# A change to a kernel

A Trainium2 kernel in raw Bass for eight cores. Each change is traced through the code before it is run; then its result is given, and at the end why.

## The inputs

From the reference program:

~~~python
D_MODEL = 1024
BATCH = 1
SEQ = 128
DEPTH = 1
DEC_BATCH = 1
DEC_SEQ = 1024
PAST_LEN = 256
GRID_W = 64
CHUNK = 128
EPS = 1e-6
N_DIR = 2
SSD_D_INNER = 1024
SSD_HEADDIM = 64
SSD_HEADS = SSD_D_INNER // SSD_HEADDIM
SSD_GROUPS = 4
SSD_STATE = 64
SSD_CONV = 3
SSD_CONV_CH = SSD_D_INNER + 2 * SSD_GROUPS * SSD_STATE
ML_HEADS = 8
ML_DV = 128
ML_DK = 64
ML_V_WIDTH = ML_HEADS * ML_DV
ML_QK_WIDTH = ML_HEADS * ML_DK
D_FF = 2816
FFN_CONV = 3
IN_SPLITS = (SSD_D_INNER, SSD_CONV_CH, N_DIR * SSD_HEADS, ML_QK_WIDTH, ML_QK_WIDTH, ML_V_WIDTH,
             ML_V_WIDTH, N_DIR * ML_HEADS, N_DIR * ML_HEADS, 2 * D_MODEL)
IN_COLS = sum(IN_SPLITS)
kernel_name = 'hybrid_ssd_mlstm_diffusion_step'
~~~

## The kernel

This version passes the check below. Parts that the changes do not touch are left out, as marked.

~~~python
from contextlib import ExitStack
import numpy as np
import concourse.bass as bass
from concourse import mybir
F32 = mybir.dt.float32
F32R = mybir.dt.float32r
BF16 = mybir.dt.bfloat16
ACT = mybir.ActivationFunctionType
ALU = mybir.AluOpType
AX = mybir.AxisListType
CORES = 8
P = 128
D = 1024
KD = D // P
CTX = 128
LAT = 1024
GRID_W = 64
# ... lines 18 to 20 left out
OWN_L = OWN_R * GRID_W
WIN = OWN_L + 2 * GRID_W
OUTER = LAT - WIN
OWN_C = CTX // CORES
SEL = OWN_C + 2
# ... lines 26 to 28 left out
ALL = T + SEL + EDGE
# ... lines 30 to 32 left out
M = SEL + WIN
# ... lines 34 to 38 left out
NB = 3
AB = ALL // NB
# ... lines 41 to 43 left out
GROUP = 32
MH, DV, DK = 8, 128, 64
# ... lines 46 to 49 left out
FT = FF // P
# ... lines 51 to 63 left out
for _n, _w in (("ident", P), ("le", P), ("gt", P), ("ge", P), ("lt", P), ("ones", P), ("row127", P),
               ("row0", P), ("sign", 1), ("fwd", 1), ("bwd", 1), ("eps", 1), ("half0", 1), ("half1", 1), ("i16", 16),
               ("s8", 2), ("selp", SEL), ("le_sel", SEL), ("ge_sel", SEL), ("lone", 1), ("s36", SEL), ("before", NO), ("after", NO), ("seg_l", SEGS), ("seg_r", SEGS)):
# ... lines 67 to 71 left out
TX, TK, TQ, TZ, TO, TG = 1, 13, 17, 21, 29, 37
TC = TX + 10
NT = 53
SCAN_COLS = ((0, 0, W1), (1, O0, OUTER // 2), (2, O0 + OUTER // 2, OUTER // 2))
# ... lines 76 to 83 left out
RING, OUT_RING, XC_RING, K_RING, V_RING, UP_RING = 4, 3, 3, 3, 3, 4
O_RING = RING
STORED = {"m": 16 * 2, "ssd": 16 * 3, "ml": 16 * 4, "y": 16 * (4 + KD)}
def build(nc, a, o):
    scr = {
# ... lines 89 to 92 left out
        "gate": nc.dram_tensor("scr_gate", [2, P, KD, M], F32).ap(),
        "v": nc.dram_tensor("scr_v", [NA, P, D], F32).ap(),
    }
    with ExitStack() as ctx:
# ... lines 97 to 100 left out
        k["con"] = ctx.enter_context(nc.sbuf_tensor("con", [P, NCON], F32))
# ... lines 102 to 106 left out
        raw = ctx.enter_context(nc.sbuf_tensor("raw", [P, RING, KD, P], F32))
        flat = branch[:, :, :, :].rearrange("p a b c -> p (a b c)")
        early = {"u": flat[:, 0:3 * ALL].rearrange("p (r t) -> p r t", r=3),
                 "out": flat[:, 0:OUT_RING * T].rearrange("p (r t) -> p r t", r=OUT_RING),
                 "stored": [nc.alloc_semaphore(f"stored{i}") for i in range(OUT_RING)],
                 "xc": raw[:, :, :, :].rearrange("p a b c -> p (a b c)")[:, 0:XC_RING * 10 * C].rearrange(
                     "p (r i t) -> p r i t", r=XC_RING, i=10),
                 "xc_in": [nc.alloc_semaphore(f"xc_in{i}") for i in range(XC_RING)]}
        OPEN.clear()
        with ExitStack() as proj:
            cond = proj.enter_context(nc.sbuf_tensor("cond", [P, KD, GROUP], F32))
# ... lines 118 to 124 stand in the diff
        clear_sems(nc)
        ahead = {"raw": raw,
                 "gate": ctx.enter_context(nc.sbuf_tensor("gate_ml", [P, KD, M], F32)),
                 "raw_in": open_sems(nc, *[f"o_raw{i}" for i in range(O_RING)])}
        ahead["gate_in"], = open_sems(nc, "o_gate_ml")
        with ExitStack() as scan:
            ml = {"kc": scan.enter_context(nc.sbuf_tensor("kc", [P, K_RING, 4, C], F32)),
# ... lines 132 to 142 left out
        place = ctx.enter_context(nc.sbuf_tensor("place", [P, NFC], F32))
        up = {n: ctx.enter_context(nc.sbuf_tensor(f"{n}_u", [P, UP_RING, KD, P], dt)) for n, dt in
              (("raw", F32), ("wh", F32R), ("wl", F32R))}
        up["raw_in"] = open_sems(nc, *[f"u_raw{i}" for i in range(UP_RING)])
# ... lines 147 to 153 left out
def const(k, name, rows=slice(0, P), n=None, i=0):
    n = n or (P if CC[name] < 8 * P else 1)
    return k["con"][rows, CC[name] + i:CC[name] + i + n]
class Chain:
    def __init__(self, eng, sem):
        self.eng, self.sem, self.n = eng, sem, 0
# ... lines 160 to 162 left out
    def sync(self):
        self.eng.wait_ge(self.sem, self.n)
# ... lines 165 to 169 left out
    sems = [nc.alloc_semaphore(n) for n in names]
    OPEN.extend(sems)
    return sems
def clear_sems(nc, first=0):
    nc.clear_and_free_semaphores(OPEN[first:])
    nc.all_engine_barrier()
# ... lines 176 to 181 stand in the diff
        for bank, t0, n in cols:
            ins = pe.matmul(acc[:, bank, 0:n], w, act[:, kt, t0:t0 + n],
                            start=(kt == 0 and s), stop=(last_k and e))
    return ins
def ada_unit(pe, acc, cond, w, n):
    for kk in range(2):
        kt = 2 * (n % 4) + kk
        rows = slice(GROUP * (kt % 4), GROUP * (kt % 4 + 1))
        ins = pe.matmul(acc[rows, :], cond[:, kt, :], w[:, 4 * kk:4 * kk + 4, :], start=(kt < 4), stop=(kt >= 4),
                        skip_group_check=True)
    return ins
def ada_sum(pe, k, pmod, line, b):
    for j in range(4):
        ins = pe.matmul(pmod[:, 4 * b + j, :], line[:, j * P:(j + 1) * P], const(k, "s8", n=2), start=True, stop=True)
    return ins
def norm_mix(nc, a, k, cond, uh, ul, raw, raw_in, first, u):
# ... lines 198 to 215 stand in the diff
            "mod_done", "cond_ready", "scl_ready", "xn_ready", "u_ready", "hi_done", "lo_s", "lo_v", "lo_p", "chain_nm")
        x_in = open_sems(nc, *[f"x_in{i}" for i in range(KD)])
        wa_in = open_sems(nc, *[f"wa_in{i}" for i in range(OWN_RING)])
        unit_done, line_ready, cond_zero, ones_ready = open_sems(
            nc, "unit_done", "line_ready", "cond_zero", "ones_ready")
        block = ctx.enter_context(nc.Block())
        UNITS = 16
        LINES = (0, 2, 1, 3)
        HALF = KD // 2
        def unit(j):
            return 4 * LINES[j // 4] + j % 4
        def low_u_done(eng, i):
            if i < HALF:
                eng.wait_ge(lo_s, i + 1)
            elif i % 2:
                eng.wait_ge(lo_p, (i - HALF) // 2 + 1)
            else:
                eng.wait_ge(lo_v, (i - HALF) // 2 + 1)
        def pmod_at(half, i):
            return pmod[:, half, 2 * i:2 * i + 2]
        PART = ((0, slice(0, S0 + SEL)), (1, slice(S0 + SEL, ALL)))
        def low_part(eng, i):
            eng.wait_ge(hi_done, i + 1)
            return eng.tensor_tensor(ul[:, i, :], u[:, i % 3, :], uh[:, i, :].bitcast(F32), ALU.subtract)
        @block.sync
        def _(sp):
            sp.dma_start(craw[:, :, :], a["cond"]).then_inc(cond_in, 16)
            for i in range(KD):
                sp.dma_start(x[:, i, :], a["xT"][:, i, :]).then_inc(x_in[i], 16)
            sp.dma_start(k["con"][:, :], a["consts"]).then_inc(con_in, 16)
            for j in range(UNITS):
                if j >= OWN_RING:
                    sp.wait_ge(unit_done, j - OWN_RING + 1)
# ... lines 249 to 260 stand in the diff
            act.wait_ge(cond_zero, 1)
            act.activation(cond[:, :, 0:2], craw[:, :, :], ACT.Silu).then_inc(cond_ready, 1)
            for i in range(KD):
                act.wait_ge(x_in[i], 16)
                if i >= 3:
                    act.wait_ge(*((ss_done, (i - 3) // 2 + 1) if (i - 3) % 2 else (sq_used, (i - 3) // 2 + 1)))
                act.activation(sq[:, i % 3, :], x[:, i, :], ACT.Square).then_inc(sq_ready, 1)
            act.wait_ge(ss_done, HALF)
            act.wait_ge(con_in, 16)
            act.activation(rstd[:, :].rearrange("p (b n) -> p b n", n=AB), ss, ACT.Ln, bias=const(k, "eps"), scale=1.0 / D).then_inc(log, 1)
            act.wait_ge(log, 1)
            act.activation(rstd[:, :], rstd[:, :], ACT.Exp, scale=-0.5).then_inc(rstd_ready, 1)
            def line_out(b):
# ... lines 274 to 280 stand in the diff
                scaled = i < HALF
                act.wait_ge(u_ready if scaled else xn_ready, i % HALF + 1)
                for s, t in PART:
# ... lines 284 to 301 stand in the diff
            for p in range(HALF):
                pe.wait_ge(sq_used, p + 1)
                for bank in range(NB):
                    m = pe.matmul(ss[:, bank, :], ones[:, :], sq[:, (2 * p + 1) % 3, bank * AB:(bank + 1) * AB],
# ... lines 306 to 338 stand in the diff
            dve.memset(cond[:, :, :], 0.0).then_inc(cond_zero, 1)
            dve.memset(ones[:, :], 1.0).then_inc(ones_ready, 1)
            for p in range(HALF):
                dve.wait_ge(sq_ready, 2 * p + 2)
                pair = sq[:, (2 * p + 1) % 3, :]
                dve.tensor_tensor(pair, pair, sq[:, 2 * p % 3, :], ALU.add).then_inc(sq_used, 1)
            def modulation(half):
                dve.wait_ge(mod_done, 2 * half + 2)
                dve.wait_ge(par_in, 16)
                i0 = HALF * half
                for n0 in (i0, KD + i0):
                    src = pmod[:, half, 2 * n0:2 * (n0 + HALF)].rearrange("p (i s) -> p i s", s=2)
                    link.put(dve.tensor_tensor(k["mod"][:, n0:n0 + HALF, :], src,
                                               spread(col(k, "b_ada", n0, HALF).unsqueeze(2), [P, HALF, 2]), ALU.add))
                link.sync()
                for s in range(2):
                    dve.scalar_tensor_tensor(out=scl[:, i0:i0 + HALF, s], in0=k["mod"][:, KD + i0:KD + i0 + HALF, s],
                                             scalar=1.0, in1=col(k, "norm_mix", i0, HALF), op0=ALU.add,
                                             op1=ALU.mult).then_inc(scl_ready, 1)
                dve.wait_ge(scl_ready, 2 * half + 2)
            def scaled(i):
                if i >= 3:
                    low_u_done(dve, i - 3)
                for s, t in PART:
                    m = dve.scalar_tensor_tensor(out=u[:, i % 3, t], in0=x[:, i, t], scalar=scl[:, i, s:s + 1],
                                                 in1=rstd[:, t], op0=ALU.mult, op1=ALU.mult)
                m.then_inc(u_ready, 1)
            def shifted_low(i):
                dve.wait_ge(hi_done, i + 1)
                for s, t in PART:
                    m = dve.scalar_tensor_tensor(out=ul[:, i, t], in0=u[:, i % 3, t], scalar=k["mod"][:, i, s:s + 1],
                                                 in1=uh[:, i, t].bitcast(F32), op0=ALU.add, op1=ALU.subtract)
                m.then_inc(lo_s, 1)
            def modulated(i):
                dve.wait_ge(xn_ready, i - HALF + 1)
                low_u_done(dve, i - 3)
                for s, t in PART:
                    m = dve.tensor_scalar(u[:, i % 3, t], x[:, i, t], scl[:, i, s:s + 1], k["mod"][:, i, s:s + 1],
                                          ALU.mult, ALU.add)
                m.then_inc(u_ready, 1)
# ... lines 379 to 399 stand in the diff
            pool.wait_ge(rstd_ready, 1)
            for i in range(HALF, KD):
                pool.tensor_tensor(x[:, i, :], x[:, i, :], rstd[:, :], ALU.mult).then_inc(xn_ready, 1)
            for i in range(HALF + 1, KD, 2):
                pool.wait_ge(u_ready, i + 1)
                low_part(pool, i).then_inc(lo_p, 1)
            pool.wait_ge(lo_p, HALF // 2)
def schedule():
# ... lines 408 to 419 stand in the diff
def tile_cols(i):
    if TC <= i < TK:
        return QUERY_COLS
    return MIX_COLS if i >= TQ else SCAN_COLS
V_BLOCKS, V_WIDTH, V_PARTS = 2, 512, 4
def load_v(sp, a, raw, raw_in, m):
    b, p = m // V_PARTS, m % V_PARTS
    n = len(schedule()[0]) + m
    H = KD // V_PARTS
    sp.dma_start(raw[:, n % RING, :, :].rearrange("p a b -> p (a b)"),
                 a["w_in_v"][b][:, p * H:(p + 1) * H, :].rearrange("p k w -> p (k w)")).then_inc(raw_in[n % RING], 16)
# ... lines 431 to 444 stand in the diff
        ML = slice(32, 48)
        SSD = slice(0, 32)
        row = {n: ctx.enter_context(nc.sbuf_tensor("row_" + n, [48, T], F32)) for n in
               ("a", "b", "e", "u", "l", "sp")}
        row["w"] = ctx.enter_context(nc.sbuf_tensor("row_w", [48, OUTER], F32))
        row["x"] = row["g2"] = row["a"]
        row["d"], row["mf"], row["mb"] = row["b"], row["e"], row["u"]
        row["mm"] = row["l"][:, OUTER:T]
        counted = ctx.enter_context(nc.sbuf_tensor("g_counted", [48, OUTER], F32))
# ... lines 454 to 462 left out
        pg = ctx.enter_context(nc.psum_tensor("pg", [P, 512], F32))
        tok = pg[:, 0:NA * 48].rearrange("p (c r) -> p c r", c=NA)
        tok_m = modbank[:, 96:96 + NC * 16].rearrange("p (c r) -> p c r", c=NC)
        GATE_STEPS = {TQ + 1 + n: name for n, name in enumerate(("dt_ig", "dec", "ecum", "end", "dbc", "outer"))}
        G0 = min(GATE_STEPS)
        hi_done, lo_done, tile_done = first["hi"], first["lo"], first["done"]
        evac_done, mod_done, pad_zero, pad_ready, conv_done, ob_ready, chain, counted_in, v_done, v_used = open_sems(
            nc, "evac_done", "mod2_done", "pad_zero", "pad_ready", "conv_done", "ob_ready", "chain_pc", "counted_in",
            "v_done", "v_used")
        unit_done, line_ready = open_sems(nc, "ada_unit", "ada_line")
        chain_rows, ex, u1, ln_in, ln_out, a_exp, rows_done, tok_done, tok_out, ends_done, em_out = open_sems(
            nc, "chain_rows", "g_exp", "g_u1", "g_ln_in", "g_ln_out", "g_aexp", "rows_done", "g_tok_done",
            "g_tok_out", "g_ends_done", "g_em_out")
        block = ctx.enter_context(nc.Block())
        jobs, units = schedule()
# ... lines 478 to 484 stand in the diff
        V0 = NT - TX
        def v_acc(n):
            return acc[(n // 3 + NT) % 2][:, n % 3, :]
# ... lines 488 to 501 stand in the diff
                return
# ... lines 503 to 520 stand in the diff
                    sp.wait_ge(hi_done, j + 1)
                    sp.wait_ge(lo_done, j + 1)
                else:
                    sp.wait_ge(unit_done, j - 15)
                src = a["w_in_ch"][i] if kind == "w" else a["w_ada"][i]
                sp.dma_start(raw[:, n % RING, :, :], src).then_inc(raw_in[n % RING], 16)
            for n in range(VALL):
                sp.wait_ge(hi_done, NT + n - RING + 1)
                sp.wait_ge(lo_done, NT + n - RING + 1)
                load_v(sp, a, raw, raw_in, n)
            sp.wait_ge(hi_done, NT + VALL)
            sp.wait_ge(lo_done, NT + VALL)
# ... lines 533 to 541 left out
        def arrived(eng, job):
            n = slot[job] if job in slot else len(jobs) + job[1] - NT
            eng.wait_ge(raw_in[n % RING], 16 * (n // RING + 1))
            return raw[:, n % RING, :, :]
        @block.tensor
        def _(pe):
            idn, i16 = const(k, "ident", slice(0, 48), 48), k["con"][ML, CC["i16"]:CC["i16"] + 16]
            quarters = (slice(0, 16), slice(16, 32), slice(32, 40), slice(40, 48))
            def gate_step(i):
                name, n = GATE_STEPS[i], i - G0
                if n == 0:
                    pe.wait_ge(rows_done, 1)
                    pe.wait_ge(line_ready, 8)
# ... lines 555 to 562 left out
                if name in ("ecum", "end"):
                    masks, own = (("le", "ge"), "d") if name == "ecum" else (("gt", "lt"), "w")
                    for j, cols in enumerate(quarters):
                        pe.matmul(tok[:, 0:NC, cols], const(k, masks[j % 2]), g["dec"][:, :, cols], start=(j == 0),
                                  stop=False, skip_group_check=True)
                    for c in range(NC):
                        m = pe.matmul(tok[:, c, 32:48], row[own][ML, c * C:(c + 1) * C], i16, start=False,
                                      stop=(c == NC - 1), skip_group_check=True)
                if name == "dbc":
                    for j, cols in enumerate(quarters):
                        m = pe.matmul(tok[:, 0:NC, cols], const(k, ("row127", "row0")[j % 2]), g["ecum"][:, :, cols],
                                      start=(j == 0), stop=(j == 3), skip_group_check=True)
                if name == "outer":
                    for c in range(NO):
                        pe.transpose(tok[:, c, :], row["l"][:, c * C:(c + 1) * C], idn)
# ... lines 578 to 584 stand in the diff
                    if i >= 2:
                        pe.wait_ge(evac_done, i - 1)
                    hi, lo = weight_slot(i)
                    for kt in range(KD):
                        m = split_product(pe, acc[i % 2], hi[:, kt, :], lo[:, kt, :], uh, ul, kt,
                                          tile_cols(i), kt == KD - 1)
                    m.then_inc(tile_done, 1)
                    if i - 1 in ada_ends:
                        b = ada_ends[i - 1]
                        pe.wait_ge(line_ready, b - 3)
                        ada_sum(pe, k, pmod, line, b).then_inc(mod_done, 1)
                    if i in GATE_STEPS:
                        gate_step(i)
                else:
                    w = arrived(pe, ("ada", i))
                    if i % 4 == 0 and i > 16:
                        pe.wait_ge(line_ready, i // 4 - 4)
                    ada_unit(pe, pg[:, :], cond, w, i).then_inc(unit_done, 1)
            for n, (b, c) in enumerate(VJOBS):
                if n < 2 * 3:
                    pe.wait_ge(evac_done, NT - 1 + n // 3)
                else:
                    pe.wait_ge(ob_ready, V0 + n - 2 * 3 + 1)
                for kt in range(KD):
                    part = NT + V_PARTS * b + kt // H
                    if c == 0 and kt % H == 0:
                        pe.wait_ge(hi_done, part + 1)
                        pe.wait_ge(lo_done, part + 1)
                    vh, vl = (v_part(x)[:, kt % H, :] for x in weight_slot(part))
                    for q, (x, w) in enumerate(((uh, vh), (uh, vl), (ul, vh))):
# ... lines 615 to 620 left out
        def _(act):
            def high(i):
                w = arrived(act, ("w", i))
                slot_free(act, i)
                act.activation(weight_slot(i)[0], w, ACT.Copy).then_inc(hi_done, 1)
# ... lines 626 to 629 left out
            def silu(i):
# ... lines 631 to 633 left out
                w = Q if i >= TC else T
# ... lines 635 to 637 left out
            for i in range(NT):
                for n in weights_at(i):
                    high(n)
                if i - 1 in ada_ends:
                    b = ada_ends[i - 1]
                    act.wait_ge(unit_done, 4 * b - 12)
                    if b > 4:
                        act.wait_ge(mod_done, b - 4)
                    act.activation(line[:, :], pg[:, :], ACT.Copy).then_inc(line_ready, 1)
# ... lines 647 to 663 left out
                act.wait_ge(tile_done, i + 1)
                if i < TX:
                    for rows, dst in ((slice(0, 48), row["a"][:, :]), (slice(64, 80), row["b"][ML, :])):
                        for t, view in PARTS[:2]:
                            act.activation(dst[:, t], view(acc[i % 2])[rows], ACT.Copy)
                        t, view = PARTS[2]
                        m = act.activation(dst[:, t].rearrange("p (b n) -> p b n", b=2), view(acc[i % 2])[rows],
                                           ACT.Copy)
                    m.then_inc(evac_done, 1)
                elif i < TK:
# ... lines 674 to 678 left out
                    act.activation(pad_c[:, i % 2, 1:1 + CTX], ctx_view(acc[i % 2]), ACT.Copy).then_inc(pad_ready, 1)
# ... lines 680 to 728 left out
        def _(dve):
            link = Chain(dve, chain)
            def low(i):
                w = arrived(dve, ("w", i))
                dve.wait_ge(hi_done, i + 1)
                hi, lo = weight_slot(i)
                dve.tensor_tensor(lo, w, hi.bitcast(F32), ALU.subtract).then_inc(lo_done, 1)
            def conv(i):
# ... lines 737 to 741 left out
                first, last, before, after = xl[:, :, 1], xl[:, :, GRID_W], xl[:, :, 0], xl[:, :, GRID_W + 1]
# ... lines 743 to 763 left out
            def gate_rows():
# ... lines 765 to 793 left out
                fw, bw = const(k, "fwd", ML), const(k, "bwd", ML)
# ... lines 795 to 881 left out
            dve.wait_ge(mod_done, 8)
# ... lines 883 to 917 left out
def ssd(nc, a, k, g, scr, o, branch, ml, early):
    with ExitStack() as ctx:
        x = ctx.enter_context(nc.sbuf_tensor("x_tok", [P, NC, D], F32))
        b = ctx.enter_context(nc.sbuf_tensor("b_tok", [P, NC, SG * SN], F32))
        snap = ctx.enter_context(nc.sbuf_tensor("snap", [P, NC - 1, 512], F32))
        sf = ctx.enter_context(nc.sbuf_tensor("sf", [P, 2, 512], F32))
# ... lines 924 to 956 left out
def ssd_states(nc, a, k, g, scr, o, x, b, snap, sf, f, early):
    with ExitStack() as ctx:
# ... lines 959 to 1048 left out
        def _(pool):
# ... lines 1050 to 1065 left out
            for s in range(OUT_RING):
                pool.wait_ge(early["stored"][s], 16 * len(range(s, NT - TX + V_BLOCKS * NA, OUT_RING)))
        @block.vector
        def _(dve):
# ... lines 1070 to 1091 left out
            first, last = sf[:, 1, :], snap[:, NC - 2, :]
# ... lines 1093 to 1109 left out
def ssd_forward(nc, a, k, g, scr, x, b, snap, sf, f, branch, ml):
    with ExitStack() as ctx:
# ... lines 1112 to 1119 left out
        after = ctx.enter_context(nc.sbuf_tensor("after_s", [P, P], F32R))
# ... lines 1121 to 1189 left out
        def _(pe):
# ... lines 1191 to 1214 left out
            for u in range(STEPS):
                c, r = u // SG, u % SG
                if u < U:
                    if r % 2 == 0:
# ... lines 1219 to 1223 left out
                        else:
# ... lines 1225 to 1227 left out
                            for d in range(2):
                                s = sf[:, c % 2, :] if d == 0 else snap[:, c - 1, :]
                                for gp in range(2):
                                    gh = v % 2
                                    m = pe.matmul(fb[:, d, gp * 256:gp * 256 + 256], cm[:, c % 2, gp, gh, :],
                                                  s[:, gh * 256:gh * 256 + 256], start=True, stop=True,
                                                  skip_group_check=True)
# ... lines 1235 to 1316 left out
        def _(dve):
            link = Chain(dve, chain)
            dve.wait_ge(split_hi, 1)
            dve.tensor_tensor(dl[:, :, :], g["dec"][:, :, 0:SH], dh[:, :, :].bitcast(F32),
                              ALU.subtract).then_inc(split_lo, 1)
# ... lines 1322 to 1429 left out
def mlstm(nc, a, k, g, scr, o, branch, ml, ahead):
    with ExitStack() as ctx:
        kt = ctx.enter_context(nc.sbuf_tensor("k_tok", [P, NC, MH * DK], F32))
        snap = ctx.enter_context(nc.sbuf_tensor("snap_c", [P, NC - 1, 4, DV1], F32))
        cf = ctx.enter_context(nc.sbuf_tensor("cf", [P, 2, 4, DV1], F32))
# ... lines 1435 to 1443 left out
def mlstm_states(nc, a, k, g, scr, o, ml, kt, snap, cf, f):
    with ExitStack() as ctx:
# ... lines 1446 to 1546 left out
        def _(dve):
# ... lines 1548 to 1564 left out
            first, last = cf[:, 1, :, :], snap[:, NC - 2, :, :]
# ... lines 1566 to 1576 left out
def mlstm_forward(nc, a, k, g, scr, v, kt, snap, cf, f, branch, ahead):
    with ExitStack() as ctx:
# ... lines 1579 to 1585 left out
        after = ctx.enter_context(nc.sbuf_tensor("after", [P, 2, P], F32R))
# ... lines 1587 to 1594 left out
        ss = ctx.enter_context(nc.sbuf_tensor("ss_m", [P, 2, MH], F32))
# ... lines 1596 to 1619 left out
        ML = slice(32, 48)
# ... lines 1621 to 1633 left out
        def _(sp):
# ... lines 1635 to 1638 left out
            for i in range(O_RING):
                sp.dma_start(ahead["raw"][:, i, :, :], a["w_o"][i]).then_inc(ahead["raw_in"][i], 16)
# ... lines 1641 to 1674 left out
        def _(pe):
# ... lines 1676 to 1684 left out
            pe.matmul(misc[0:SEL, 64:80], const(k, "selp", n=SEL), g["em"][:, 0, :], start=True, stop=True,
                      skip_group_check=True).then_inc(pick_done, 1)
# ... lines 1687 to 1696 left out
            for w in range(U + 7):
                c, r = w // 4, w % 4
                if w < U:
# ... lines 1700 to 1727 left out
                    if c == 0:
                        pe.matmul(arg[:, w % 2, :, 0:nq], const(k, "ones"), nms[:, heads, :], start=False, stop=False,
                                  skip_group_check=True)
# ... lines 1731 to 1733 left out
                    pe.matmul(arg[:, w % 2, :, 0:nq], negi[:, :], mk[:, d, :, :] if c else mks[:, d, :, :], start=False,
                              stop=True, skip_group_check=True).then_inc(arg_done, 1)
                if 1 <= w <= U:
# ... lines 1737 to 1743 left out
                    for j in range(2):
# ... lines 1745 to 1747 left out
                        for i in range(2):
# ... lines 1749 to 1753 left out
                            if cn >= 1:
                                pe.wait_ge(snap_ready, 1)
                                st = cf[:, cn % 2, h // 2, :] if d == 0 else snap[:, cn - 1, h // 2, :]
                                m = pe.matmul(dst, qw[:, d, h % 2, h // 2, :], st, start=False, stop=True,
                                              skip_group_check=True)
# ... lines 1759 to 1781 left out
        def _(act):
# ... lines 1783 to 1798 left out
            for w in range(U + 7):
# ... lines 1800 to 1832 left out
                if r == 3 and 1 <= c <= NC:
# ... lines 1834 to 1838 left out
                    act.activation(ss[rows, cc % 2, :], ss[rows, cc % 2, :], ACT.Exp, scale=-0.5).then_inc(rs_done, 1)
        @block.vector
        def _(dve):
            link = Chain(dve, chain)
            dve.wait_ge(split_hi, 1)
            dve.tensor_tensor(fl[:, :, :], g["dec"][:, :, 32:48], fh[:, :, :].bitcast(F32),
                              ALU.subtract).then_inc(split_lo, 1)
# ... lines 1846 to 1949 left out
def out_proj(nc, a, k, h, rstd, place, branch, ahead, up, scr):
    with ExitStack() as ctx:
        NT3, WS = 3 * KD, 3
        raw, raw_in, gate_ml, gate_in = ahead["raw"], ahead["raw_in"], ahead["gate"], ahead["gate_in"]
        wh = ctx.enter_context(nc.sbuf_tensor("wh_o", [P, WS, KD, P], F32R))
        wl = ctx.enter_context(nc.sbuf_tensor("wl_o", [P, WS, KD, P], F32R))
        ah = ctx.enter_context(nc.sbuf_tensor("a_hi", [P, 2, KD, M], F32R))
        al = ctx.enter_context(nc.sbuf_tensor("a_lo", [P, 2, KD, M], F32R))
# ... lines 1958 to 1965 left out
        acc = ctx.enter_context(nc.psum_tensor("acc_o", [P, 4, 512], F32))
        ss = ctx.enter_context(nc.psum_tensor("ss_o", [P, 2, 512], F32))
        w_hi, w_lo, a_hi, a_lo, tile_done, out_done, chain, place_in, x_in, gate_s_in = open_sems(
# ... lines 1969 to 1974 left out
        h_ready, sqh_ready, ss_done, log, rstd_ready = open_sems(
# ... lines 1976 to 1979 left out
        def low_done(eng, i):
            eng.wait_ge(lo_pool if i % 2 else w_lo, i // 2 + 1)
        def low(eng, i):
            eng.wait_ge(w_hi, i + 1)
            eng.tensor_tensor(wl[:, i % WS, :, :], raw[:, i % O_RING, :, :], wh[:, i % WS, :, :].bitcast(F32),
                              ALU.subtract).then_inc(lo_pool if i % 2 else w_lo, 1)
# ... lines 1986 to 1991 left out
        def _(sp):
            for i in range(O_RING, NT3):
                low_done(sp, i - O_RING)
                sp.dma_start(raw[:, i % O_RING, :, :], a["w_o"][i]).then_inc(raw_in[i % O_RING], 16)
                if i >= NT3 - UP_RING:
                    j = i - NT3 + UP_RING
                    sp.dma_start(up["raw"][:, j, :, :], a["w_up"][j]).then_inc(up["raw_in"][j], 16)
# ... lines 1999 to 2022 left out
        def _(act):
            def weight(i):
                act.wait_ge(raw_in[i % O_RING], 16 * (i // O_RING + 1))
                if i >= WS:
                    act.wait_ge(tile_done, i - WS + 1)
                act.activation(wh[:, i % WS, :, :], raw[:, i % O_RING, :, :], ACT.Copy).then_inc(w_hi, 1)
            def moved_first(q):
                act.wait_ge(tile_done, KD)
# ... lines 2031 to 2054 left out
            for i in range(NT3):
# ... lines 2056 to 2075 left out
                if NT3 - UP_RING <= i < NT3 - 1:
                    j = i - NT3 + UP_RING
                    act.wait_ge(up["raw_in"][j], 16)
                    act.activation(up["wh"][:, j, :, :], up["raw"][:, j, :, :], ACT.Copy).then_inc(up["w_hi"], 1)
# ... lines 2080 to 2083 left out
            act.wait_ge(rstd_ready, 1)
        @block.tensor
        def _(pe):
            LAG = 3
            def square_sum(q):
                pe.wait_ge(sqh_ready, q + 1)
                return pe.matmul(ss[:, 1, 0:M], const(k, "ones"), sq_h[:, q, :], start=(q == 0), stop=(q == KD - 1),
                                 skip_group_check=True)
            for i in range(NT3):
# ... lines 2093 to 2103 left out
                m.then_inc(tile_done, 1)
# ... lines 2105 to 2115 left out
        def _(dve):
            link = Chain(dve, chain)
            def operand_step(gi, q):
                dve.wait_ge(a_hi, gi * KD + q + 1)
                hi = ah[:, gi % 2, q, :].bitcast(F32)
# ... lines 2121 to 2146 left out
            for i in range(NT3):
# ... lines 2148 to 2162 left out
                if NT3 - UP_RING <= i < NT3 - 1:
                    j = i - NT3 + UP_RING
                    dve.wait_ge(up["w_hi"], j + 1)
                    dve.tensor_tensor(up["wl"][:, j, :, :], up["raw"][:, j, :, :], up["wh"][:, j, :, :].bitcast(F32),
                                      ALU.subtract).then_inc(up["w_lo"], 1)
# ... lines 2168 to 2171 left out
                dve.wait_ge(tile_done, i + 1)
# ... lines 2173 to 2201 left out
def ffn(nc, a, k, h, rstd, place, up_, o):
    with ExitStack() as ctx:
        NU, WR, DR, YR, LAG, READY = 2 * FT, UP_RING, 3, 3, 1, UP_RING - 1
        PER_BANK = 3
        raw, raw_in = up_["raw"], up_["raw_in"]
        wh, wl, w_hi, w_lo = (up_[n] for n in ("wh", "wl", "w_hi", "w_lo"))
# ... lines 2208 to 2210 left out
        dr = ctx.enter_context(nc.sbuf_tensor("raw_d", [P, DR, D], F32))
# ... lines 2212 to 2223 left out
        uacc = ctx.enter_context(nc.psum_tensor("uacc", [P, 4, 512], F32))
# ... lines 2225 to 2227 left out
        d_tok, c_tok, ss = dr[:, 0, :], dr[0:2 * SEL, 1, :], uacc[:, 3, :]
# ... lines 2229 to 2234 left out
        sq_ready, ss_done, log, rstd_ready, y_ready, v_half, d_out_a, d_out_v, turned = open_sems(
# ... lines 2236 to 2240 left out
        def own(yf):
# ... lines 2242 to 2247 left out
        def _(sp):
            for i in range(NU):
                if i >= UP_RING:
                    sp.wait_ge(w_lo, i - UP_RING + 1)
                    sp.dma_start(raw[:, i % UP_RING, :, :], a["w_up"][i]).then_inc(raw_in[i % UP_RING], 16)
# ... lines 2253 to 2262 left out
        def _(pe):
            def up_step(i, kt):
# ... lines 2265 to 2271 left out
                else:
# ... lines 2273 to 2275 left out
                    m = pe.matmul(dst[:, 0:OWN], l_, u[:, kt, 0, OWN0:M], start=False, stop=last,
                                  skip_group_check=True)
# ... lines 2278 to 2287 left out
            def down(f):
# ... lines 2289 to 2292 left out
                g_, first, last = f % YR, f == 0, f == FT - 1
# ... lines 2294 to 2315 left out
            for i in range(KD):
# ... lines 2317 to 2319 left out
                pe.matmul(down_place(i)[:, OWN_L:OWN], c_tok[:, cols], const(k, "s36", slice(0, 2 * SEL), SEL),
                          start=True, stop=True, skip_group_check=True).then_inc(turned, 1)
# ... lines 2322 to 2326 left out
        def _(act):
            def high(i):
                act.wait_ge(raw_in[i % UP_RING], 16 * (i // UP_RING + 1))
                if i >= WR:
                    act.wait_ge(up_done, i - WR + 1)
                act.activation(wh[:, i % WR, :, :], raw[:, i % UP_RING, :, :], ACT.Copy).then_inc(w_hi, 1)
# ... lines 2333 to 2396 left out
            act.activation(rstd_y[:, :], ss[:, 0:OWN], ACT.Ln, bias=const(k, "eps"), scale=1.0 / D).then_inc(log, 1)
            act.wait_ge(log, 1)
            act.activation(rstd_y[:, :], rstd_y[:, :], ACT.Exp, scale=-0.5).then_inc(rstd_ready, 1)
        @block.vector
        def _(dve):
            link = Chain(dve, chain)
            def scaled(i):
                if i >= 3:
                    dve.wait_ge(u_lo, i - 2)
                for s, t in ((0, CONTEXT), (1, LATENT)):
                    link.put(dve.scalar_tensor_tensor(out=xn[:, i % 3, t], in0=h[:, i, t],
                                                      scalar=k["scl2"][:, i, s:s + 1], in1=rstd[:, t], op0=ALU.mult,
                                                      op1=ALU.mult))
                link.sync()
                dve.scalar_tensor_tensor(out=xn[:, i % 3, CONTEXT], in0=place[:, FC["exists"]:FC["exists"] + SEL],
                                         scalar=shift(i, 0), in1=xn[:, i % 3, CONTEXT], op0=ALU.mult,
                                         op1=ALU.add).then_inc(xn_ready, 1)
            def low_u(i):
# ... lines 2415 to 2418 left out
                dve.tensor_tensor(u[:, i, 1, CONTEXT], xn[:, i % 3, CONTEXT], u[:, i, 0, CONTEXT].bitcast(F32),
                                  ALU.subtract).then_inc(u_lo, 1)
# ... lines 2421 to 2432 left out
            def low(i):
                dve.wait_ge(w_hi, i + 1)
                dve.tensor_tensor(wl[:, i % WR, :, :], raw[:, i % UP_RING, :, :], wh[:, i % WR, :, :].bitcast(F32),
                                  ALU.subtract).then_inc(w_lo, 1)
            def low_down(f):
                dve.wait_ge(d_hi, f + 1)
                dve.tensor_tensor(dl[:, f % DR, :], dr[:, f % DR, :], dh[:, f % DR, :].bitcast(F32),
                                  ALU.subtract).then_inc(d_lo, 1)
# ... lines 2441 to 2480 left out
            dve.wait_ge(rstd_ready, 1)
# ... lines 2482 to 2531 left out
    after = np.arange(OUTER) < LAT - WIN - w0
# ... lines 2533 to 2557 left out
def lay_out(i):
# ... lines 2559 to 2608 left out
    for core in range(CORES):
# ... lines 2610 to 2612 left out
        t0 = OWN_L * core
# ... lines 2614 to 2616 left out
        own = {"xT": x, "x_ffn": by_channel(x_ffn), "consts": con, "counted": counted, "place": place}
# ... lines 2618 to 2638 left out
~~~

## The check

Each version is built for the chip and then run in the instruction-level simulator with its race detector on. The run must end, and the outputs must be finite and agree with the reference within bounds. A version can fail by a data race, a semaphore race, a deadlock, NaN or inf, wrong values, a read of memory that it has not written, or a refusal by the build. The simulator fills memory that was never written with NaN and refuses most reads of bytes that still belong to an earlier tile.

## Change 1, to the kernel above

~~~diff
--- before.py
+++ after.py
@@ -118,7 +118,9 @@
             uh = proj.enter_context(nc.sbuf_tensor("uh", [P, KD, ALL], F32R))
             ul = proj.enter_context(nc.sbuf_tensor("ul", [P, KD, ALL], F32R))
             raw_in = open_sems(nc, *[f"raw_in{i}" for i in range(RING)])
-            first = {"acc": proj.enter_context(nc.psum_tensor("acc0", [P, 3, 512], F32))}
+            first = {"acc": [proj.enter_context(nc.psum_tensor(f"acc{i}", [P, 3, 512], F32)) for i in range(2)],
+                     "wh": proj.enter_context(nc.sbuf_tensor("wh", [P, FIRST + 1, KD, P], F32R)),
+                     "wl": proj.enter_context(nc.sbuf_tensor("wl", [P, FIRST + 1, KD, P], F32R))}
             first["hi"], first["lo"], first["done"] = open_sems(nc, "w_hi_done", "w_lo_done", "tile_done")
             norm_mix(nc, a, k, cond, uh, ul, raw, raw_in, first, early["u"])
             project(nc, a, k, g, cond, uh, ul, raw, raw_in, first, scr, o, early)
@@ -176,6 +178,7 @@
     del OPEN[first:]
 def spread(x, shape):
     return x.to_broadcast(shape)
+FIRST = 2
 def split_product(pe, acc, wh, wl, ah, al, kt, cols, last_k):
     ins = None
     for w, act, s, e in ((wh, ah, True, False), (wh, al, False, False), (wl, ah, False, True)):
@@ -198,18 +201,18 @@
     with ExitStack() as ctx:
         OWN_RING = 6
         x = ctx.enter_context(nc.sbuf_tensor("x", [P, KD, ALL], F32))
-        own = ctx.enter_context(nc.sbuf_tensor("wa", [P, OWN_RING - RING + 1, KD, P], F32))
-        wa = [raw[:, n, :, :] for n in range(1, RING)] + [own[:, n, :, :] for n in range(OWN_RING - RING + 1)]
-        fw = ctx.enter_context(nc.sbuf_tensor("first_w", [P, 2, KD, P], F32R))
+        own = ctx.enter_context(nc.sbuf_tensor("wa", [P, OWN_RING - RING + FIRST, KD, P], F32))
+        wa = [raw[:, n, :, :] for n in range(FIRST, RING)] + [own[:, n, :, :] for n in range(OWN_RING - RING + FIRST)]
+        wh, wl = first["wh"], first["wl"]
         line = ctx.enter_context(nc.sbuf_tensor("mod_line", [P, 2, 512], F32))
         sq = u
         rstd = ctx.enter_context(nc.sbuf_tensor("rstd", [P, ALL], F32))
         ones = ctx.enter_context(nc.sbuf_tensor("ones_nm", [P, P], F32))
         scl = ctx.enter_context(nc.sbuf_tensor("scl", [P, KD, 2], F32))
         craw = ctx.enter_context(nc.sbuf_tensor("craw", [P, KD, 2], F32))
-        acc = ctx.enter_context(nc.psum_tensor("ada", [P, 2, 512], F32))
-        ss = first["acc"][:, :, 0:AB]
-        pmod = ctx.enter_context(nc.psum_tensor("pmod", [P, 2, 512], F32))
+        acc = ctx.enter_context(nc.psum_tensor("ada", [P, 512], F32))
+        ss = first["acc"][0][:, :, 0:AB]
+        pmod = ctx.enter_context(nc.psum_tensor("pmod", [P, 512], F32))[:, 0:64].rearrange("p (h n) -> p h n", h=2)
         (par_in, con_in, cond_in, sq_ready, sq_used, ss_done, log, rstd_ready, mod_done, cond_ready,
          scl_ready, xn_ready, u_ready, hi_done, lo_s, lo_v, lo_p, chain) = open_sems(
             nc, "par_in", "con_in", "cond_in", "sq_ready", "sq_used", "ss_done", "log", "rstd_ready",
@@ -249,12 +252,17 @@
                 sp.dma_start(wa[j % OWN_RING], a["w_ada"][unit(j)]).then_inc(wa_in[j % OWN_RING], 16)
                 if j == 2:
                     sp.dma_start(k["par"][:, :], a["params"]).then_inc(par_in, 16)
-                if j == UNITS // 2 + 1:
-                    sp.dma_start(raw[:, 0, :, :], first_load(a, 0)).then_inc(raw_in[0], 16)
-            for n in range(1, RING):
-                last = max(j for j in range(UNITS) if j % OWN_RING == n - 1)
+                if j in (5, UNITS // 2 - 1):
+                    n = 0 if j == 5 else 1
+                    sp.dma_start(raw[:, n, :, :], first_load(a, n)).then_inc(raw_in[n], 16)
+            for n in range(FIRST, RING):
+                last = max(j for j in range(UNITS) if j % OWN_RING == n - FIRST)
                 sp.wait_ge(unit_done, last + 1)
                 sp.dma_start(raw[:, n, :, :], first_load(a, n)).then_inc(raw_in[n], 16)
+                if n == FIRST:
+                    sp.wait_ge(first["hi"], 1)
+                    sp.wait_ge(first["lo"], 1)
+                    sp.dma_start(raw[:, 0, :, :], first_load(a, RING)).then_inc(raw_in[0], 16)
         @block.scalar
         def _(act):
             act.wait_ge(cond_in, 16)
@@ -274,7 +282,7 @@
                 if b >= 2:
                     act.wait_ge(mod_done, b - 1)
                 act.wait_ge(unit_done, 4 * b + 4)
-                act.activation(line[:, b % 2, :], acc[:, b % 2, :], ACT.Copy).then_inc(line_ready, 1)
+                act.activation(line[:, b % 2, :], acc[:, :], ACT.Copy).then_inc(line_ready, 1)
             def modulated_high(i):
                 if i % HALF == 0:
                     act.wait_ge(scl_ready, 2 * (i // HALF) + 2)
@@ -284,18 +292,22 @@
                     m = act.activation(uh[:, i, t], (u[:, i % 3, t] if scaled else x[:, i, t]), ACT.Identity,
                                        bias=k["mod"][:, i, s:s + 1], scale=1.0 if scaled else scl[:, i, s:s + 1])
                 m.then_inc(hi_done, 1)
-            for b in range(2):
-                line_out(b)
-            for i in range(2):
+            def weight_high(i):
+                n = weight_at(i)
+                act.wait_ge(raw_in[n % RING], 16 * (n // RING + 1))
+                act.activation(wh[:, i, :, :], raw[:, n % RING, :, :], ACT.Copy).then_inc(first["hi"], 1)
+            line_out(0)
+            weight_high(0)
+            line_out(1)
+            modulated_high(0)
+            weight_high(1)
+            for i in range(1, HALF):
                 modulated_high(i)
-            act.wait_ge(raw_in[0], 16)
-            act.activation(fw[:, 0, :, :], raw[:, 0, :, :], ACT.Copy).then_inc(first["hi"], 1)
-            for i in range(2, HALF):
-                modulated_high(i)
-            for b in range(2, UNITS // 4):
-                line_out(b)
+                if i >= HALF - 2:
+                    line_out(i)
             for i in range(HALF, KD):
                 modulated_high(i)
+            weight_high(2)
         @block.tensor
         def _(pe):
             pe.wait_ge(ones_ready, 1)
@@ -306,33 +318,62 @@
                                   start=(p == 0), stop=(p == HALF - 1))
                 m.then_inc(ss_done, 1)
             pe.wait_ge(cond_ready, 1)
-            def first_tile(kt):
+            def unit_step(j):
+                b = j // 4
+                if j % 4 == 0 and b:
+                    pe.wait_ge(line_ready, b)
+                pe.wait_ge(wa_in[j % OWN_RING], 16 * (j // OWN_RING + 1))
+                ada_unit(pe, acc[:, :], cond, wa[j % OWN_RING], j).then_inc(unit_done, 1)
+            def sum_step(b):
+                pe.wait_ge(line_ready, b + 1)
+                pe.wait_ge(con_in, 16)
+                if b == 2:
+                    pe.wait_ge(scl_ready, 2)
+                for n in range(4):
+                    m = pe.matmul(pmod_at(b // 2, 4 * LINES[b] + n), line[:, b % 2, n * P:(n + 1) * P],
+                                  const(k, "s8", n=2), start=True, stop=True, skip_group_check=True)
+                m.then_inc(mod_done, 1)
+            def dense(kt, i):
                 if kt == 0:
-                    pe.wait_ge(first["hi"], 1)
-                    pe.wait_ge(first["lo"], 1)
+                    pe.wait_ge(first["hi"], i + 1)
+                    pe.wait_ge(first["lo"], i + 1)
                     pe.wait_ge(rstd_ready, 1)
                 pe.wait_ge(hi_done, kt + 1)
                 low_u_done(pe, kt)
-                return split_product(pe, first["acc"], fw[:, 0, kt, :], fw[:, 1, kt, :], uh, ul, kt, SCAN_COLS,
-                                     kt == KD - 1)
-            for j in range(UNITS):
-                b = j // 4
-                if j % 4 == 0 and b >= 2:
-                    pe.wait_ge(line_ready, b - 1)
-                pe.wait_ge(wa_in[j % OWN_RING], 16 * (j // OWN_RING + 1))
-                m = ada_unit(pe, acc[:, b % 2, :], cond, wa[j % OWN_RING], j)
-                m.then_inc(unit_done, 1)
-                if j % 4 == 0 and b or j == UNITS - 1:
-                    bs = b if j == UNITS - 1 else b - 1
-                    pe.wait_ge(line_ready, bs + 1)
-                    pe.wait_ge(con_in, 16)
-                    for n in range(4):
-                        m = pe.matmul(pmod_at(bs // 2, 4 * LINES[bs] + n), line[:, bs % 2, n * P:(n + 1) * P],
-                                      const(k, "s8", n=2), start=True, stop=True)
-                    m.then_inc(mod_done, 1)
-            for kt in range(KD):
-                m = first_tile(kt)
-            m.then_inc(first["done"], 1)
+                m = None
+                for w, x, s, e in ((wh, uh, True, False), (wl, uh, False, False), (wh, ul, False, True)):
+                    for bank, t0, n in SCAN_COLS:
+                        m = pe.matmul(first["acc"][i][:, bank, 0:n], w[:, i, kt, :], x[:, kt, t0:t0 + n],
+                                      start=(kt == 0 and s), stop=(kt == KD - 1 and e), skip_group_check=True)
+                if kt == KD - 1:
+                    m.then_inc(first["done"], 1)
+            for j in range(4):
+                unit_step(j)
+            for j in range(4, 8):
+                unit_step(j)
+                if j == 4:
+                    sum_step(0)
+            sum_step(1)
+            dense(0, 0)
+            dense(0, 1)
+            unit_step(8)
+            unit_step(9)
+            dense(1, 0)
+            dense(1, 1)
+            unit_step(10)
+            unit_step(11)
+            dense(2, 0)
+            for j in range(12, 16):
+                unit_step(j)
+            dense(2, 1)
+            sum_step(2)
+            sum_step(3)
+            for kt in (3, 4):
+                for i in range(2):
+                    dense(kt, i)
+            for i in range(2):
+                for kt in range(5, KD):
+                    dense(kt, i)
         @block.vector
         def _(dve):
             link = Chain(dve, chain)
@@ -379,21 +420,26 @@
                 if i % 2 == 0:
                     dve.wait_ge(u_ready, i + 1)
                     low_part(dve, i).then_inc(lo_v, 1)
+            def weight_low(i):
+                dve.wait_ge(first["hi"], i + 1)
+                dve.tensor_tensor(wl[:, i, :, :], raw[:, weight_at(i) % RING, :, :], wh[:, i, :, :].bitcast(F32),
+                                  ALU.subtract).then_inc(first["lo"], 1)
+            weight_low(0)
             modulation(0)
             dve.wait_ge(rstd_ready, 1)
             scaled(0)
             scaled(1)
-            dve.wait_ge(first["hi"], 1)
-            dve.tensor_tensor(fw[:, 1, :, :], raw[:, 0, :, :], fw[:, 0, :, :].bitcast(F32),
-                              ALU.subtract).then_inc(first["lo"], 1)
+            shifted_low(0)
+            weight_low(1)
             scaled(2)
-            for i in range(HALF):
+            for i in range(1, HALF):
                 shifted_low(i)
-                if i + 3 < HALF:
-                    scaled(i + 3)
+                if i + 2 < HALF:
+                    scaled(i + 2)
             modulation(1)
             for i in range(HALF, KD):
                 modulated(i)
+            weight_low(2)
             dve.wait_ge(lo_v, HALF // 2)
         @block.gpsimd
         def _(pool):
@@ -408,12 +454,14 @@
     jobs, units, n = [], {i: [] for i in range(NT)}, 16
     for i in range(NT):
         jobs.append(("w", i))
-        for _ in range(2 if i <= TC or TK <= i < TQ else 0):
-            if n < 48:
-                units[i].append(n)
-                jobs.append(("ada", n))
-                n += 1
+        for _ in range(2 if 1 <= i < TQ else 0):
+            units[i].append(n)
+            jobs.append(("ada", n))
+            n += 1
+    assert n == 48
     return jobs, units
+def weight_at(i):
+    return schedule()[0].index(("w", i))
 def first_load(a, n):
     kind, i = schedule()[0][n]
     return a["w_in_ch" if kind == "w" else "w_ada"][i]
@@ -431,14 +479,12 @@
 def project(nc, a, k, g, cond, uh, ul, raw, raw_in, first, scr, o, early):
     with ExitStack() as ctx:
         ORING, ob, stored = OUT_RING, early["out"], early["stored"]
-        wh = ctx.enter_context(nc.sbuf_tensor("wh", [P, 2, KD, P], F32R))
-        wl = ctx.enter_context(nc.sbuf_tensor("wl", [P, 2, KD, P], F32R))
+        wh4 = ctx.enter_context(nc.sbuf_tensor("wh4", [P, KD, P], F32R))
+        wl4 = ctx.enter_context(nc.sbuf_tensor("wl4", [P, KD, P], F32R))
         pad_c = ctx.enter_context(nc.sbuf_tensor("pad_c", [P, 2, CTX + 2], F32))
         pad_l = ctx.enter_context(nc.sbuf_tensor("pad_l", [P, 2, SEGS, GRID_W + 2], F32))
         cv = ctx.enter_context(nc.sbuf_tensor("cv", [P, 2, T], F32))
-        acc = [first["acc"], ctx.enter_context(nc.psum_tensor("acc1", [P, 3, 512], F32))]
-        ah = ctx.enter_context(nc.sbuf_tensor("ada_h", [P, 2, KD, P], F32R))
-        al = ctx.enter_context(nc.sbuf_tensor("ada_l", [P, 2, KD, P], F32R))
+        acc = first["acc"]
         line = ctx.enter_context(nc.sbuf_tensor("mod_line2", [P, 512], F32))
         modbank = ctx.enter_context(nc.psum_tensor("pmod2", [P, 512], F32))
         pmod = modbank[:, 0:96].rearrange("p (i s) -> p i s", s=2)
@@ -478,7 +524,7 @@
         ada_ends = {i: n // 4 for i in range(NT) for n in units[i] if n % 4 == 3}
         slot = {job: n for n, job in enumerate(jobs)}
         outs = [i for i in range(NT) if i >= TX]
-        ADA_FREE, SLOTS = 18, 4
+        AHEAD, SLOTS = TQ + 1, 4
         VJOBS = [(b, c) for b in range(V_BLOCKS) for c in range(NA)]
         VALL = V_BLOCKS * V_PARTS
         H = KD // V_PARTS
@@ -488,14 +534,14 @@
         def v_part(x):
             return x.rearrange("p a b -> p (a b)").rearrange("p (k w) -> p k w", w=V_WIDTH)
         def weight_slot(i):
-            n = (i - ADA_FREE) % SLOTS
-            if i >= ADA_FREE and n >= 2:
-                return ah[:, n - 2], al[:, n - 2]
-            return wh[:, n % 2], wl[:, n % 2]
+            n = i % SLOTS
+            if n > FIRST:
+                return wh4[:, :, :], wl4[:, :, :]
+            return first["wh"][:, n], first["wl"][:, n]
         def weights_at(i):
-            if i < ADA_FREE + 2:
-                return [i + 1]
-            return [n for n in ([i + 1, i + 2] if i == ADA_FREE + 2 else [i + 2]) if n < NT + V_PARTS]
+            if i <= AHEAD:
+                return [i + 1] if i + 1 > FIRST else []
+            return [n for n in ([i + 1, i + 2] if i == AHEAD + 1 else [i + 2]) if n < NT + V_PARTS]
         def slot_free(eng, i):
             if i == NT + VALL - 1:
                 eng.wait_ge(v_done, NA)
@@ -503,18 +549,15 @@
             if i >= NT + V_PARTS:
                 eng.wait_ge(v_used, i - NT - V_PARTS + 1)
                 return
-            if i >= ADA_FREE + 2:
-                eng.wait_ge(unit_done, 32)
-            last = i - 4 if i >= ADA_FREE + 4 else i - 2
-            if last >= 0:
-                eng.wait_ge(tile_done, last + 1)
+            if i >= SLOTS:
+                eng.wait_ge(tile_done, i - SLOTS + 1)
         def out_slot(i):
             return (i - TX) % ORING, (i - TX) // ORING
         @block.sync
         def _(sp):
             sp.dma_start(counted[:, :], a["counted"]).then_inc(counted_in, 16)
             for n, (kind, i) in enumerate(jobs):
-                if n < RING:
+                if n <= RING:
                     continue
                 was, j = jobs[n - RING]
                 if was == "w":
@@ -578,7 +621,7 @@
                     m = pe.matmul(tok[:, NO, :], const(k, "ones", slice(0, 48)), diag[:, :], start=True, stop=True,
                                   skip_group_check=True)
                 m.then_inc(tok_done, 1)
-            for kind, i in jobs[1:]:
+            for kind, i in jobs[FIRST:]:
                 if kind == "w":
                     pe.wait_ge(hi_done, i + 1)
                     pe.wait_ge(lo_done, i + 1)
~~~

### Trace

1. Hunks in diff order.
   - build: `acc` becomes two 3-bank tensors; `wh`/`wl` get 3 slots each and live over both blocks.
   - `FIRST = 2`.
   - norm_mix tensors: `own` has 4 slots, `wa` takes raw 2 and 3, `fw` is gone, `ada` and `pmod` are one bank each.
   - Sync queue: w0 is loaded at j=5, w1 at j=7, then raw 2, job 4 into raw 0, then raw 3.
   - Scalar: new order with `weight_high`.
   - Tensor: `unit_step`, `sum_step`, `dense`.
   - Vector: `weight_low`.
   - `schedule` and `weight_at`.
   - project: `wh4`/`wl4`, the slot functions, sync skip `n <= RING`, tensor start at `jobs[FIRST:]`.

2. PSUM banks. norm_mix holds 3+3+1+1 = 8. project holds 6 inherited banks plus `pmod2` and `pg`, also 8. `pmod[:, 0:64]` splits into 2 by 32 columns; the largest `2*i+2` is 32. Both fit.

3. SBUF. Per partition, norm_mix gains 24 KiB (`wh`, `wl`) plus 4 KiB (`own`) and loses 8 KiB. Several sizes are unprinted, so the total cannot be formed, but the two phases can be compared. Assuming T=1152, norm_mix on top of the common tensors has x about 37.5 KB, own 16, wh/wl 24, line 4, rstd 4.7 and ones 0.5, about 87 KB. project has weights 32 KB (unchanged by the diff), six rows about 27.6, row_w and counted about 6, cv 9.2, pads about 9 and line 2, about 86 KB, plus the tensors of lines 454 to 462. project fitted before at this size, so norm_mix likely fits; a small risk stays.

4. Job list. Tile 0 has no units and tiles 1 to 16 have two each: 32 units, n = 48, so the assert holds. Jobs are w0, w1, a16, a17, w2, a18, a19, w3. `weight_at` gives 0, 1, 4. w2 sits in raw 0 and waits for 32, its second load.

5. Raw reuse in norm_mix. `wa` = raw 2, raw 3, own 0..3: six entries. Units 12 and 13 are the last in raw 2 and raw 3, and the loads wait for `unit_done` 13 and 14. Raw 0 is reloaded after `first["hi"]` 1 and `first["lo"]` 1, so both readers of w0 are done. raw_in[0] is 16, then 32, and the scalar wait for 16 precedes hi 1. Raw 1 receives only w1 here.

6. Can the Tensor and Scalar orders lock? Scalar: line 0, w0, line 1, high 0, w1, high 1, high 2, line 2, high 3, line 3, high 4..7, w2. Tensor: units 0..3; unit 4 waits for line_ready 1; sum 0; units 5..7; sum 1 waits for line_ready 2. `dense(0, 0)` needs hi 1, lo 1, hi_done 1, lo_s 1; `dense(0, 1)` needs hi 2 and lo 2. Vector supplies the lo and lo_s counts: low w0, modulation 0, scaled 0 and 1, shifted_low 0, low w1. From Tensor, modulation 0 needs only the two sums, which precede dense 0. w1's load at j=7 needs unit_done 2. No cycle.

7. Middle trip. Units 8 and 9 need line_ready 2. dense(1) needs high 1 and shifted_low 1. Units 10 and 11 make unit_done 12 before dense(2, 0), so line 2 is not stuck behind it. Dense(2, 0) needs high 2, already ahead of line 2 on Scalar. Unit 12 waits for line_ready 3. Units 12..15 give 16 for line 3. High 3 needs scaled(3), issued after shifted_low(1). Sum 2 and sum 3 follow, modulation(1) gets mod_done 4, then dense(3) and up. The sync queue's j=15 needs unit_done 10, from unit 9. Everything advances.

8. Does the single `ada` bank collide? Unit 4b waits `pe.wait_ge(line_ready, b)`, so the Scalar copy of line b-1 is complete. For `line`, copy 2 waits for mod_done 1 and copy 3 for mod_done 2, freeing both halves.

9. `pmod` halves now share a bank, where the PSUM page of the Trainium skill makes a Tensor write beside a Vector read an error even at disjoint columns. Vector reads half 0 after mod_done 2; sum 2 waits for `scl_ready` 2. Those increments follow `link.sync()` on the reads. Half 1 is read at mod_done 4, after the last sum. A later start clears bits, not data, so half 0 is not harmed.

10. `acc0` is first `ss`. `dense` waits for `rstd_ready` before writing; the Ln that reads it finished earlier. kt=0 starts each bank once, and tiles 0 and 1 use different banks. Interleaving leaves their bits apart. Done counts go 1 for tile 0, then 2 for tile 1, because the last loop is tile-major.

11. `u` slots: scaled(3) overwrites slot 0 after lo_s 1, which followed hi_done 1, so both readers are done. modulated(4) waits for lo_s 2. The earlier `sq` use ended with rstd_ready.

12. Entry to project: hi and lo are 3, done is 2. Tensor starts at a16, reading raw 2 at raw_in 16, then a17, w2. w2 waits for evac_done 1. Sync begins at n=5, waiting for hi 2 and lo 2; n=6 waits for unit 1; n=8 into raw 0 waits for hi 3 and lo 3.

13. `weights_at`: i=0,1 give none, i=2 gives 3, up to i=18 gives 19, i=19 gives 20 and 21, i=20 gives 22. Nothing is skipped or repeated. Slot 3 is `wh4`. Weight 4 waits for tile_done 1, weight 21 for tile_done 18, both reached. w_i is job 3i-2 through 16; high(i+1) needs job 3i-3, the second unit of tile i-1, which Tensor runs before w_i. At i=19, w21 is job 53 and replaces job 49 = w17, long split.

14. `ada_ends`: 2→4, 4→5, ..., 16→11. At i=3 Scalar copies after unit_done 4; Tensor sums after w3. a20 waits for line_ready 1. The last line copy is at Scalar i=17, before gate step 18, which waits for line_ready 8. mod_done reaches 8 after w17.

15. V parts 53..56 take slots 1,2,3,0 after tiles 49..52; 57..60 repeat them under `v_used`. `wh4[:, :, :]` has the three dimensions that `v_part` needs. The removed `unit_done` 32 wait stood before the first use of `ah`/`al`, which no longer exist. The Vector caller of `low` is in left-out lines.

16. No fault follows from the printed lines. The riskiest new access is sum 2 writing the `pmod` bank that Vector reads for half 0, closed by `pe.wait_ge(scl_ready, 2)`. What remains is the unprinted SBUF total. The forecast is that the version passes.

Verdict before the run: it passes the check (chance of passing: 84 in 100).

### Result

The version passed the check. It also gave the right result on a Trainium2 chip.

## Why change 1 passed

A near version failed with a data race:

~~~text
PsumBankConflict: PSUM bank conflict (core 0): DVE READ(acc1) and the earlier PE WRITE(acc1) both use PSUM bank 5, partitions 0-31, and nothing orders them: the earlier instruction is PE instruction #132 and engine DVE is only synchronized with PE instructions through #114.
Prior Instruction I-358 :  PE Matmult out=[dt.float32@acc1_set+1024:[[1536, 128], [1, 384]]] in=[dt.float32r@ul_set+4308:[[9384, 128], [1, 384]], dt.float32r@wh_set+1408:[[3072, 128], [1, 128]]] start_tensor_calc=False stop_tensor_calc=False tile_size=(128, 128) tile_position=(0, 0) 
[cut]
~~~

From that version to this one (the hunks that bear on the fault; 3 others are left out):

~~~diff
--- before.py
+++ after.py
@@ -211,7 +211,7 @@
         scl = ctx.enter_context(nc.sbuf_tensor("scl", [P, KD, 2], F32))
         craw = ctx.enter_context(nc.sbuf_tensor("craw", [P, KD, 2], F32))
-        acc = ctx.enter_context(nc.psum_tensor("ada", [P, 2, 512], F32))
+        acc = ctx.enter_context(nc.psum_tensor("ada", [P, 512], F32))
         ss = first["acc"][0][:, :, 0:AB]
-        pmod = first["acc"][1][:, 1:3, 512 - 32:512]
+        pmod = ctx.enter_context(nc.psum_tensor("pmod", [P, 512], F32))[:, 0:64].rearrange("p (h n) -> p h n", h=2)
         (par_in, con_in, cond_in, sq_ready, sq_used, ss_done, log, rstd_ready, mod_done, cond_ready,
          scl_ready, xn_ready, u_ready, hi_done, lo_s, lo_v, lo_p, chain) = open_sems(
@@ -283,5 +283,5 @@
                     act.wait_ge(mod_done, b - 1)
                 act.wait_ge(unit_done, 4 * b + 4)
-                act.activation(line[:, b % 2, :], acc[:, b % 2, :], ACT.Copy).then_inc(line_ready, 1)
+                act.activation(line[:, b % 2, :], acc[:, :], ACT.Copy).then_inc(line_ready, 1)
             def modulated_high(i):
                 if i % HALF == 0:
@@ -321,11 +321,13 @@
             def unit_step(j):
                 b = j // 4
-                if j % 4 == 0 and b >= 2:
-                    pe.wait_ge(line_ready, b - 1)
+                if j % 4 == 0 and b:
+                    pe.wait_ge(line_ready, b)
                 pe.wait_ge(wa_in[j % OWN_RING], 16 * (j // OWN_RING + 1))
-                ada_unit(pe, acc[:, b % 2, :], cond, wa[j % OWN_RING], j).then_inc(unit_done, 1)
+                ada_unit(pe, acc[:, :], cond, wa[j % OWN_RING], j).then_inc(unit_done, 1)
             def sum_step(b):
                 pe.wait_ge(line_ready, b + 1)
                 pe.wait_ge(con_in, 16)
+                if b == 2:
+                    pe.wait_ge(scl_ready, 2)
                 for n in range(4):
                     m = pe.matmul(pmod_at(b // 2, 4 * LINES[b] + n), line[:, b % 2, n * P:(n + 1) * P],
~~~

The place most likely to break is the `pmod` bank, which PE fills and DVE reads while PE goes on with the first two tiles.

In the near version, `pmod = first["acc"][1][:, 1:3, 512 - 32:512]` put half 1 in the third bank of `acc1`, bank 5. `modulation(1)` reads it after `mod_done` 4. PE does not wait for that read: `dense(3, 1)` needs only `hi_done` 4 and `lo_s` 4, and DVE issues `shifted_low(3)` before `modulation(1)`. The operands fit: `acc1_set+1024` is the third bank, and `wh_set+1408` is slot 1, kt 3. So do the counts. If #114 ends `sum_step(3)`, two `dense` calls of nine matmuls end at #132. The printed part of the message does not name the DVE instruction, but half 1 of `pmod` is all that DVE reads from bank 5 in this block, so it is the `modulation(1)` read.

The passing version gives `pmod` a bank of its own, so no `dense` write meets that read. Its two halves now share this bank, and `pe.wait_ge(scl_ready, 2)` holds `sum_step(2)` until DVE has read half 0. The bank is paid for by a single-bank `ada`, guarded by `pe.wait_ge(line_ready, b)`. Removing either wait was not run.

The rule is that of the PSUM page and the message: two engines in one bank and quadrant need an order, even at disjoint columns.

The trace in hindsight. Step 9 decided it, with step 8 for the single `ada` bank and step 2 for the bank count. Step 9 closes the half-against-half conflict; step 2 counts `pmod` as a bank apart from the six of `acc`, which is what the near version lacked.

One detail of step 15 is false: part 60 is `NT + VALL - 1`, so `slot_free` makes it wait for `v_done` at `NA` and return; only parts 57 to 59 wait for `v_used`. The diff does not touch that branch, and the verdict does not turn on it. 

Step 3 rested on sizes from left-out lines and an assumed T=1152; the result settles that the tensors fit. Step 15 left the DVE caller of `low` to unseen lines, and the pass settles that too in the simulator. The separate chip run gave the right result.

To carry over. When a change moves a small PSUM result into, or out of, a bank that a matmul stream also writes, list each vector or scalar read of that bank and find the wait that holds the next matmul into it, whatever columns the two use.
